# Tile-0 merge phase: sample-row merge placed on GpSimd, prompt rows only on VectorE, and the x load for tile 1 split into row blocks

A Trainium2 kernel in raw Bass, reviewed for correctness before it was run.

## The reference

~~~python
import jax, jax.numpy as jnp
from jax import lax
import numpy as np
D_MODEL = 1024
BATCH = 1
SEQ = 2048
DEPTH = 1
DEC_BATCH = 8
DEC_SEQ = 8
PAST_LEN = 2048
PAGE_SIZE = 128
CONV_DIM = 1024
CONV_WIDTH = 3
N_HEADS = 8
N_KV_HEADS = 2
HEAD_DIM = 128
ATT_DIM = N_HEADS * HEAD_DIM
N_IDX_HEADS = 8
IDX_DIM = 64
TOPK_MAX = 256
Q_BLOCK = 128
EPS = 1e-6
NEG_INF = -1e30
kernel_name = "gated_conv_dsa_parallel_hybrid_step"
def _proj_sizes():
    return (CONV_DIM, CONV_DIM, CONV_DIM, CONV_DIM,
            ATT_DIM, N_KV_HEADS * HEAD_DIM, N_KV_HEADS * HEAD_DIM,
            N_IDX_HEADS * IDX_DIM, IDX_DIM, N_IDX_HEADS, ATT_DIM,
            D_MODEL, D_MODEL)
def _split_proj(p):
    offs = np.cumsum(np.array(_proj_sizes()))[:-1].tolist()
    return jnp.split(p, offs, axis=-1)
def _rms(x, g):
    xf = x.astype(jnp.float32)
    xf = xf * lax.rsqrt(jnp.mean(xf * xf, axis=-1, keepdims=True) + EPS)
    return xf.astype(x.dtype) * g
def _adaln(x, c, norm_g, w_mod, b_mod):
    mod = jax.nn.silu(c) @ w_mod + b_mod
    shift, scale, gate = jnp.split(mod, 3, axis=-1)
    h = _rms(x, norm_g) * (1 + scale[:, None, :]) + shift[:, None, :]
    return h, gate[:, None, :]
def _short_conv(prev, u, conv_w):
    t = u.shape[1]
    buf = jnp.concatenate([prev.astype(u.dtype), u], axis=1)
    y = conv_w[0] * buf[:, 0:t]
    for j in range(1, CONV_WIDTH):
        y = y + conv_w[j] * buf[:, j:j + t]
    return y, buf[:, -(CONV_WIDTH - 1):]
def _index_scores(qi, wi, kidx):
    s = jnp.einsum('btid,bsd->btis', qi.astype(jnp.float32), kidx.astype(jnp.float32)) * (IDX_DIM ** -0.5)
    w = wi.astype(jnp.float32) * (N_IDX_HEADS ** -0.5)
    return jnp.einsum('btis,bti->bts', jax.nn.relu(s), w)
def _sparse_attend(q, k_sel, v_sel, valid):
    b, t = q.shape[:2]
    qg = q.reshape(b, t, N_KV_HEADS, N_HEADS // N_KV_HEADS, HEAD_DIM).astype(jnp.float32)
    logits = jnp.einsum('btkgd,btnkd->btkgn', qg, k_sel.astype(jnp.float32)) * (HEAD_DIM ** -0.5)
    logits = jnp.where(valid[:, :, None, None, :], logits, NEG_INF)
    p = jax.nn.softmax(logits, axis=-1)
    o = jnp.einsum('btkgn,btnkd->btkgd', p, v_sel.astype(jnp.float32))
    return o.reshape(b, t, ATT_DIM).astype(q.dtype)
def _gather_rows(a, idx):
    return jax.vmap(lambda ab, ib: ab[ib])(a, idx)
def _prompt_attention(q, qi, wi, k, v, kidx):
    b, s = q.shape[:2]
    topk = min(TOPK_MAX, s // 4)
    nb = s // Q_BLOCK
    key_pos = jnp.arange(s)
    def blk(args):
        qb, qib, wib, pos = args
        sc = _index_scores(qib, wib, kidx)
        sc = jnp.where(key_pos[None, None, :] <= pos[None, :, None], sc, NEG_INF)
        _, idx = lax.top_k(sc, topk)
        valid = idx <= pos[None, :, None]
        return _sparse_attend(qb, _gather_rows(k, idx), _gather_rows(v, idx), valid)
    def to_blocks(a):
        return jnp.moveaxis(a.reshape((b, nb, Q_BLOCK) + a.shape[2:]), 1, 0)
    out = lax.map(blk, (to_blocks(q), to_blocks(qi), to_blocks(wi),
                        jnp.arange(s).reshape(nb, Q_BLOCK)))
    return jnp.moveaxis(out, 0, 1).reshape(b, s, ATT_DIM)
def _sample_attention(q, qi, wi, k_new, v_new, kidx_new, pool_k, pool_v, pool_kidx, page_table):
    db, t = q.shape[:2]
    n_pages = page_table.shape[1]
    page = pool_k.shape[1]
    past = n_pages * page
    total = past + t
    topk = min(TOPK_MAX, total // 4)
    kidx_past = pool_kidx[page_table].reshape(db, past, IDX_DIM)
    kidx_all = jnp.concatenate([kidx_past.astype(kidx_new.dtype), kidx_new], axis=1)
    qpos = past + jnp.arange(t)
    sc = _index_scores(qi, wi, kidx_all)
    sc = jnp.where(jnp.arange(total)[None, None, :] <= qpos[None, :, None], sc, NEG_INF)
    _, idx = lax.top_k(sc, topk)
    valid = idx <= qpos[None, :, None]
    in_past = idx < past
    pidx = jnp.minimum(idx, past - 1)
    phys = jax.vmap(lambda pt, i: pt[i])(page_table, pidx // page)
    off = pidx % page
    nidx = jnp.clip(idx - past, 0, t - 1)
    def pick(pool, new):
        old = pool[phys, off]
        cur = _gather_rows(new, nidx)
        return jnp.where(in_past[..., None, None], old.astype(new.dtype), cur)
    return _sparse_attend(q, pick(pool_k, k_new), pick(pool_v, v_new), valid)
def _layer(x, c, conv_prev, attend, norm_g, w_mod, b_mod, w_in, conv_w, q_norm, k_norm, w_pa, w_pb, w_out):
    b, t, _ = x.shape
    h, gate = _adaln(x, c, norm_g, w_mod, b_mod)
    (u_h, u_b, u_c, z_a, q, k, v, qi, ki, wi, z_b, g_a, g_b) = _split_proj(h @ w_in)
    q = _rms(q.reshape(b, t, N_HEADS, HEAD_DIM), q_norm)
    k = _rms(k.reshape(b, t, N_KV_HEADS, HEAD_DIM), k_norm)
    v = v.reshape(b, t, N_KV_HEADS, HEAD_DIM)
    qi = qi.reshape(b, t, N_IDX_HEADS, IDX_DIM)
    conv_out, conv_state = _short_conv(conv_prev, u_c * u_h, conv_w)
    branch_a = (u_b * conv_out) * jax.nn.silu(z_a)
    branch_b = attend(q, qi, wi, k, v, ki) * jax.nn.silu(z_b)
    merged = jax.nn.sigmoid(g_a) * (branch_a @ w_pa) + jax.nn.sigmoid(g_b) * (branch_b @ w_pb)
    y = x + gate * (merged @ w_out)
    return y, k, v, ki, conv_state
def setup_inputs(seed: int = 0) -> dict:
    key = jax.random.key(seed)
    ks = jax.random.split(key, 24)
    f32 = jnp.float32
    n_pages = PAST_LEN // PAGE_SIZE
    n_used = DEC_BATCH * n_pages
    n_phys = n_used + max(1, n_used // 4)
    p_cols = int(sum(_proj_sizes()))
    page_table = jax.random.permutation(ks[0], n_phys)[:n_used].reshape(DEC_BATCH, n_pages).astype(jnp.int32)
    nrm = lambda k, shape, s: jax.random.normal(k, shape, f32) * s
    return {
        "x_prompt": nrm(ks[1], (BATCH, SEQ, D_MODEL), 1.0),
        "x_sample": nrm(ks[2], (DEC_BATCH, DEC_SEQ, D_MODEL), 1.0),
        "c_prompt": nrm(ks[3], (BATCH, D_MODEL), 1.0),
        "c_sample": nrm(ks[4], (DEC_BATCH, D_MODEL), 1.0),
        "cache_k": nrm(ks[5], (DEPTH, n_phys, PAGE_SIZE, N_KV_HEADS, HEAD_DIM), 1.0),
        "cache_v": nrm(ks[6], (DEPTH, n_phys, PAGE_SIZE, N_KV_HEADS, HEAD_DIM), 1.0),
        "cache_kidx": nrm(ks[7], (DEPTH, n_phys, PAGE_SIZE, IDX_DIM), 1.0),
        "state_conv": nrm(ks[8], (DEPTH, DEC_BATCH, CONV_WIDTH - 1, CONV_DIM), 1.0),
        "page_table": page_table,
        "norm_g": 1.0 + nrm(ks[9], (DEPTH, D_MODEL), 0.05),
        "w_mod": nrm(ks[10], (DEPTH, D_MODEL, 3 * D_MODEL), 0.5 * D_MODEL ** -0.5),
        "b_mod": nrm(ks[11], (DEPTH, 3 * D_MODEL), 0.02),
        "w_in": nrm(ks[12], (DEPTH, D_MODEL, p_cols), D_MODEL ** -0.5),
        "conv_w": nrm(ks[13], (DEPTH, CONV_WIDTH, CONV_DIM), CONV_WIDTH ** -0.5),
        "q_norm": 1.0 + nrm(ks[14], (DEPTH, HEAD_DIM), 0.05),
        "k_norm": 1.0 + nrm(ks[15], (DEPTH, HEAD_DIM), 0.05),
        "w_proj_a": nrm(ks[16], (DEPTH, CONV_DIM, D_MODEL), CONV_DIM ** -0.5),
        "w_proj_b": nrm(ks[17], (DEPTH, ATT_DIM, D_MODEL), ATT_DIM ** -0.5),
        "w_out": nrm(ks[18], (DEPTH, D_MODEL, D_MODEL), D_MODEL ** -0.5),
    }
def reference(x_prompt, x_sample, c_prompt, c_sample, cache_k, cache_v, cache_kidx, state_conv, page_table,
              norm_g, w_mod, b_mod, w_in, conv_w, q_norm, k_norm, w_proj_a, w_proj_b, w_out):
    yp, ys = x_prompt, x_sample
    kp, vp, kip, cp = [], [], [], []
    kss, vss, kis, css = [], [], [], []
    for l in range(DEPTH):
        wl = (norm_g[l], w_mod[l], b_mod[l], w_in[l], conv_w[l], q_norm[l], k_norm[l],
              w_proj_a[l], w_proj_b[l], w_out[l])
        prev0 = jnp.zeros((yp.shape[0], CONV_WIDTH - 1, CONV_DIM), yp.dtype)
        yp, k1, v1, ki1, c1 = _layer(yp, c_prompt, prev0, _prompt_attention, *wl)
        kp.append(k1); vp.append(v1); kip.append(ki1); cp.append(c1)
        pk, pv, pki = cache_k[l], cache_v[l], cache_kidx[l]
        def attend_s(q, qi, wi, k, v, ki, pk=pk, pv=pv, pki=pki):
            return _sample_attention(q, qi, wi, k, v, ki, pk, pv, pki, page_table)
        ys, k2, v2, ki2, c2 = _layer(ys, c_sample, state_conv[l], attend_s, *wl)
        kss.append(k2); vss.append(v2); kis.append(ki2); css.append(c2)
    return (yp, ys, jnp.stack(kp), jnp.stack(vp), jnp.stack(kip), jnp.stack(cp),
            jnp.stack(kss), jnp.stack(vss), jnp.stack(kis), jnp.stack(css))
_drawn_inputs = setup_inputs
def setup_inputs(seed=0):
    import zlib
    import numpy as np
    out = dict(_drawn_inputs(seed))
    spreads = {}
    factors = {'cache_k': 6.474, 'cache_v': 5.188, 'cache_kidx': 5.534, 'q_norm': 8.0}
    for name, (base, spread) in spreads.items():
        noise = np.random.default_rng([zlib.crc32(name.encode()), seed]).standard_normal(out[name].shape)
        drawn = base * np.exp(spread * noise) if base else spread * noise
        out[name] = __import__('jax').numpy.asarray(drawn.astype(out[name].dtype))
    for name, factor in factors.items():
        out[name] = (out[name] * factor).astype(out[name].dtype)
    return out
~~~

## The kernel before

This version passed the check below.

Parts that the change does not touch are left out, as marked.

~~~python
from contextlib import ExitStack
import numpy as np
import concourse.bass as bass
from concourse import mybir
F32, F32R = mybir.dt.float32, mybir.dt.float32r
BF16, F16 = mybir.dt.bfloat16, mybir.dt.float16
U32, I32 = mybir.dt.uint32, mybir.dt.int32
ALU = mybir.AluOpType
ACT = mybir.ActivationFunctionType
AX_X = mybir.AxisListType.X
P = 128
D = 1024
SEQ = 2048
NSEQ, NNEW = 8, 8
PAGE = 128
NPAGES = 16
PAST = NPAGES * PAGE
RUN = PAST // P
PER_PAGE = PAGE // RUN
HEADS, KV, HD = 8, 2, 128
IH, ID = 8, 64
TOPK = 256
EPS = 1e-6
NEG = -1e30
TILE = 512
TILES = SEQ // TILE
BLOCKS = TILE // P
KC = D // P
NS = NSEQ * NNEW
STEPS = 28
SIZES = [("uh", 1024), ("ub", 1024), ("uc", 1024), ("za", 1024), ("q", 1024), ("k", 256), ("v", 256),
         ("qi", 512), ("ki", 64), ("wi", 8), ("zb", 1024), ("ga", 1024), ("gb", 1024)]
OFFSET = {}
# ... lines 34 to 37 left out
PROJ_A = [("ki", 0)] + [("qi", i) for i in range(IH // 2)] + [("q", h) for h in range(HEADS)] \
    + [("k", h) for h in range(KV)] + [("v", h) for h in range(KV)]
PROJ_B = [(n, f) for f in range(KC) for n in ("uh", "uc", "ub", "za")] \
    + [(n, f) for f in range(KC) for n in ("ga", "pa")] \
    + [("gb", f) for f in range(KC)] + [("zb", f) for f in range(KC)]
OUT_B = [("pb", f) for f in range(KC)]
OUT_Y = [("wo", f) for f in range(KC)]
GEMMS = [(t, n, f) for t in range(TILES) for n, f in PROJ_A + PROJ_B + OUT_B + OUT_Y]
WEIGHTS = len(GEMMS) // TILES
def parts(t):
    return ("P", "S") if t == 0 else ("P",)
PRODUCTS = [(j, p) for j, (t, n, f) in enumerate(GEMMS) for p in parts(t)]
PBANK = {jp: i % 4 for i, jp in enumerate(PRODUCTS)}
# ... lines 51 to 61 left out
def program(nc, ins, outs, plan):
    known = bool(plan)
    ctx = ExitStack()
    def signal(name, by=1):
        return Signal(ctx.enter_context(nc.semaphore(name)), plan.setdefault(name, {}), known, by)
# ... lines 67 to 83 left out
    KT = at("KT", [P, KV, SEQ], F32, rKT)
    V = at("V", [P, SEQ // P, KV * HD], F32, rV)
    KIH = at("KIH", [P, SEQ], F32R, rKH)
    KIL = at("KIL", [P, SEQ], F32R, rKL)
    HTH = at("HTH", [P, KC, TILE], F32R, rH)
    HTL = at("HTL", [P, KC, TILE], F32R, rH + 16384)
    LP = [at("LP0", [P, 2, 2, TILE], F32, rM)] + [at("LP", [P, 2, 2, SEQ], F32, rH)] * (TILES - 1)
    BBH = at("BBH", [P, KC, TILE], F32R, rH)
    BBL = at("BBL", [P, KC, TILE], F32R, rH + 16384)
    WR = [at(f"WR{i}", [P, KC, P], F32, rW + 8192 * i) for i in range(3)]
    WLH = [at(f"WLH{i}", [P, 2, KC, P], F32R, rW + 8192 * i) for i in range(3)]
    WL, WH = ([a[:, part] for a in WLH] for part in range(2))
    XN = at("XN", [P, BLOCKS, D], F32, rB)
    SQ = [at(f"SQ{i}", [P, TILE], F32, rB + 2048 * i) for i in range(2)]
    RS = [at(f"RS{i}", [P, TILE], F32, rB + 2048 * (2 + i)) for i in range(2)]
    QO = [at(f"QO{i}", [P, TILE], F32, rB + 2048 * (4 + i)) for i in range(2)]
    KO = [at(f"KO{i}", [P, BLOCKS, P], F32, a) for i, a in enumerate((rB + 2048 * 6, rB + 24576))]
    KIO = at("KIO", [P, BLOCKS, ID], F32, rB + 2048 * 7)
    AS = at("AS", [P, 4, TILE], F32, rB + 16384)
    QSQ = [at(f"QSQ{i}", [P, TILE], F32, rB + 24576 + 2048 * i) for i in range(4)]
    BAH = at("BAH", [P, KC, TILE], F32R, rB)
    BAL = at("BAL", [P, KC, TILE], F32R, rB + 16384)
    SZB = at("SZB", [P, KC, TILE], F32, rB)
    GB = at("GB", [P, KC, TILE], F32, rB + 16384)
    KLOW = at("KLOW", [P, KV, SEQ], F32R, rKT)
    KHIGH = at("KHIGH", [P, KV, SEQ], F32R, rB + 16384)
    XR = [at(f"XR{i}", [P, BLOCKS, P], F32, rB + 16384 + 2048 * i) for i in range(2)]
    GROW = at("GROW", [P, D], F32, rB + 20480)
    XY = at("XY", [P, 2, 2, TILE], F32, rB + 24576)
    YO = [at(f"YO{i}", [P, BLOCKS, P], F32, rB + 20480 + 2048 * i) for i in range(2)]
    QI = at("QI", [P, IH, TILE], F32R, rM)
    BB = at("BB", [P, HEADS, TILE], F32, rM)
    SC = at("SC", [P, BLOCKS, SEQ], F32, rS)
    MGH = at("MGH", [P, KC, TILE], F32R, rS)
    MGL = at("MGL", [P, KC, TILE], F32R, rS + 16384)
    MW = [at(f"MW{i}", [P, KC, TILE], F32, a) for i, a in enumerate((rS, rS + 16384, rB + 16384, rKT))]
    MCHUNKS = 3 * D // TILE
    MORDER = [0, 2, 1, 3, 4, 5]
    mod_place = lambda q: MORDER.index(q)
    rU = region(4 * (TILE + 2))
    U = at("U", [P, TILE + 2], F32, rU)
    rT = region(5 * 2048)
    T = [at(f"T{i}", [P, TILE], F32, rT + 2048 * i) for i in range(5)]
    QU = [at(f"QU{i}", [P, 2, P], F32, rT + 3 * 2048 + 2048 * i) for i in range(2)]
    QLOW = [at(f"QLOW{i}", [P, 2, P], F32R, rT + 3 * 2048 + 2048 * i) for i in range(2)]
    QHIGH = [at(f"QHIGH{i}", [P, 2, P], F32R, rT + 3 * 2048 + 1024 + 2048 * i) for i in range(2)]
    rJ = region(4224)
    JUNK = at("JUNK", [P, PAST + NS], BF16, rJ)
    RB = [at(f"RB{i}", [P, 256], F32, rJ + 1024 * i) for i in range(2)]
    OB = [at(f"OB{i}", [P, 256], F32, rJ + 2048 + 1024 * i) for i in range(2)]
    rGT = region(2 * TILE)
    GT = at("GT", [P, TILE], F16, rGT)
    BD = own("BD", [P, TILE], F16)
    ident = own("ident", [P, P])
    ones = own("ones", [P, P])
    COL = own("COL", [P, 58])
    MOD = own("MOD", [P, 24, 9])
    AM = own("AM", [P, KC, 9])
    WI = own("WI", [P, BLOCKS, IH])
    RQ = own("RQ", [P, BLOCKS, HEADS])
    HALO = own("HALO", [P, KC, 2])
    SMALL = own("SMALL", [P, 96])
    PFX = own("PFX", [P, TILE])
    MROW = [PFX, T[1]]
    HIN = [[T[3][:, :], T[4][:, :], T[2][:, :], U[:, 0:TILE]]] + [[T[3][:, :], T[4][:, :]]] * (TILES - 1)
# ... lines 149 to 152 left out
    EPSC = small(20, 1)
    LO, HI, MID, CNT, NEED, ABS = (small(24 + 6 * i, 5) for i in range(6))
    PM = small(60, 16).rearrange("p (u h c) -> p u h c", u=2, h=2)
    NM = small(76, 4).rearrange("p (u h) -> p u h", u=2)
    SUM = small(80, 4).rearrange("p (u h) -> p u h", u=2)
    RIN = small(84, 4).rearrange("p (u h) -> p u h", u=2)
    TAKEN = own("TAKEN", [P, 5])
# ... lines 160 to 162 left out
    WIDE = (TILE + NS) // 2
    FIRST = {what: [at(f"{what}0{x}", [P, KC, 2, WIDE], F32R, a + 2 * KC * WIDE * 4 * x) for x in range(2)]
             for what, a in (("H", rH - 4096), ("BA", rB), ("BB", rH - 4096), ("MG", rS - 4096))}
    LATER = {"H": (HTH, HTL), "BA": (BAH, BAL), "BB": (BBH, BBL), "MG": (MGH, MGL)}
    def part(t, what, x, k, p):
        if t:
            return LATER[what][x][:, k, :]
        return FIRST[what][x][:, k, :, 0:TILE // 2] if p == "P" else FIRST[what][x][:, k, :, TILE // 2:WIDE]
    def sample_part(what, x, ks=slice(0, KC)):
        return FIRST[what][x][:, ks, :, TILE // 2:WIDE]
    def paired(t, ap):
        return ap if t else ap.rearrange("p (e x) -> p e x", e=2)
    sSZB, sGB = at("sSZB", [P, KC, NS], F32, free_k[2]), at("sGB", [P, KC, NS], F32, free_k[5])
# ... lines 176 to 193 left out
    CO = at("CO", [2, D], F32, rM + 12288)
# ... lines 195 to 218 left out
    VR = at("VR", [P, SEQ // P, KV * HD], F32R, rV)
    VL_SLOT = lambda t, h: (t + 1 + h) % 3
    VL = [[at(f"VL{t}{h}", [P, 8, KV * HD], F32R, rW + 8192 * VL_SLOT(t, h)) for h in range(2)] for t in range(TILES)]
    VO = [at(f"VO{i}", [P, TILE], F32, rB + 24576 + 2048 * (1 + i)) for i in range(2)]
    VH0 = [at(f"VH0{i}", [P, TILE], F32R, rB + 24576 + 2048 * (1 + i)) for i in range(2)]
    VLO = [at(f"VLO{i}", [P, TILE], F32R, a) for i, a in enumerate((rB + 24576 + 2048 * 3, rB + 16384 + 2048 * 2))]
    VLO0 = [at(f"VLO0{i}", [P, TILE], F32R, a) for i, a in enumerate((rB + 24576 + 2048 * 3, rB + 24576))]
    PTH = [at(f"PTH{i}", [P, TILE], F32R, rT + 2048 * i) for i in range(3)]
    PTL = [at(f"PTL{i}", [P, TILE], F32R, a) for i, a in enumerate((rJ, rJ + 2048, rU))]
    R4R = [at(f"R4R{i}", [P, 4], F32R, rJ + 4096 + 32 * i) for i in range(2)]
    R4 = [r[:, :].bitcast(F32) for r in R4R]
    DG = at("DG", [P, 4, P], F32R, rKH + 6144)
    TB = [at(f"TB{i}", [P, 256], F32, rKL + 6144 + 1024 * i) for i in range(2)]
    PT = [[at(f"PT{i}", [P, TILE], F32, rM + 8192 + 2048 * i) for i in range(3)]] + [T[0:3]] * (TILES - 1)
    BBT = [SZB] + [BB] * (TILES - 1)
    ROWS = at("ROWS", [58, P], F32, rT)
    C9 = at("C9", [9, D], F32, rM + 4096)
    ST16 = at("ST16", [2 * NSEQ, D], F32, rM + 8192)
    SCT = at("SCT", [P, KC, 32], F32, rM + 12288)
    TABLE = own("TABLE", [P, NSEQ], I32)
    PIECE = own("PIECE", [P, 1], I32)
    TABLEF = own("TABLEF", [P, NSEQ])
    PIECEF = own("PIECEF", [P, 1])
    ROW = own("ROW", [P, NSEQ], U32)
    QROW = own("QROW", [P, 4, NSEQ], U32)
    QROWF = at("QROWF", [P, 4, NSEQ], F32, rGT)
    PS = ctx.enter_context(nc.psum_tensor("ps", [P, 8, TILE], F32))
# ... lines 246 to 251 left out
    RANGE, LOW = ps[7][:, 256:261], ps[7][:, 264:269]
    COUNTED = at("COUNTED", [P, SEQ], BF16, rKH)
    SIGNS = small(88, 1)
# ... lines 255 to 260 left out
    PAIRS = range(NSEQ // 2)
    GROUPS = [(e, kv) for e in range(2) for kv in range(KV)]
    PAGE_USES = [("k", 0, 0, 0), ("k", 0, 0, 1)]
# ... lines 264 to 270 left out
    LEAD = 5
    use_step = lambda what, u, c, e: 4 * u + c - 1 if what == "k" else 4 * u + c + 5
    PAGE_SLOT, PAGE_AHEAD, PAGE_STEP = [0, 1, 2, 3, 16, 17, 18], [None] * 7, [None] * 7
# ... lines 274 to 289 left out
    SAMPLE_ITEMS = NSEQ * 4 // 2
    sample_groups = lambda i: [divmod(n, 4) for n in (2 * i, 2 * i + 1)] if 0 <= i < SAMPLE_ITEMS else []
    SCORE_TURNS = {SAMPLE_ITEMS + 2: range(3), SAMPLE_ITEMS + 3: range(3, 5)}
    AFTER_PAGES = range(len(PROJ_A) + len(PROJ_B), len(PROJ_A) + len(PROJ_B) + 3)
# ... lines 294 to 340 left out
    q_scratch = nc.dram_tensor("q_scratch", [TILES, P, HEADS, TILE], F32).ap()
    gb_scratch = nc.dram_tensor("gb_scratch", [TILES, KC, P, TILE], F32).ap()
    ma_scratch = nc.dram_tensor("ma_scratch", [TILES, KC, P, TILE], F32).ap()
    vl_scratch = nc.dram_tensor("vl_scratch", [P, SEQ // P, KV * HD], F32).ap()
    g_scratch = nc.dram_tensor("g_scratch", [1, D], F32).ap()
    w_scratch = nc.dram_tensor("w_scratch", [WEIGHTS, P, 2 * KC * P], F32).ap()
# ... lines 347 to 358 left out
    UNITS = [(b, pr) for b in range(BLOCKS) for pr in range(HEADS // 2)]
    PT_USES = [(t, u, c) for t in range(TILES) for u, (b, pr) in enumerate(UNITS) for c in range((BLOCKS * t + b + 2) // 2)]
    PT_NUMBER = {use: n for n, use in enumerate(PT_USES)}
# ... lines 362 to 364 left out
    LAST_EXPS = {1: (0, 3), 2: (1, 3), 3: (1, 5)}
# ... lines 366 to 376 left out
    SEARCH_AFTER = {4 + 3 * (step // 2) + step % 2: step for step in range(STEPS)}
    mask_after = lambda t, i: i - (len(PROJ_B) - (4 if t == TILES - 1 else 6))
    NORMED = {"P": [i for i, (n, f) in enumerate(PROJ_A) if n == "k"],
              "S": [i for i, (n, f) in enumerate(PROJ_A) if n in ("k", "q")]}
    STAGED = {"P": [i for i, (n, f) in enumerate(PROJ_A) if n != "q"], "S": list(range(len(PROJ_A)))}
    STAGES = {"P": 4, "S": 8}
    stage = lambda i, p: (AS if p == "P" else sAS)[:, STAGED[p].index(i) % STAGES[p], :]
    quads = lambda i: [PROJ_A[i][1] // 4] if PROJ_A[i][0] == "q" and PROJ_A[i][1] % 4 == 3 else []
    SHARES = [{"q": 10, "k": 5, "v": 9}.get(n, 0) for n, f in PROJ_A]
    def index_share(t, i):
        units = [(b, h, c, n) for b in index_blocks(t) for h in range(IH) for c, n in pieces(width(BLOCKS * t + b))]
        m = len(units)
        return units[m * sum(SHARES[:i]) // sum(SHARES):m * sum(SHARES[:i + 1]) // sum(SHARES)]
    s3 = lambda ap: ap.rearrange("p (s t) -> p s t", s=NSEQ)
    merge_low_on_dve = lambda t, f, p: t == 0 and f >= KC - 2 and p == "P"
    mg_ready_at = lambda t, f, p: merged.at(t, f, p, "low") if merge_low_on_dve(t, f, p) else mg_ready.at(t, f, p)
    norm_at = lambda t: 4 if t else 2
    turn_after = lambda t: 3 if t else 2
    last_part = lambda t: parts(t)[-1]
    WO_FIRST = len(PROJ_A) + len(PROJ_B) + len(OUT_B)
    def out_bank(t, u):
        half, blk = divmod(u, BLOCKS)
        return 4 + blk if half else (PBANK[WEIGHTS * t + WO_FIRST - 1, "P"] + 1 + blk) % 4
    def rows_of(j):
        return WLH[j % 3][:, :, :, :].rearrange("p l k n -> p (l k n)").rearrange("p (f l x) -> p f l x", f=4, l=2)
    block = ctx.enter_context(nc.Block())
    @block.sync
    def _(sp):
# ... lines 405 to 432 left out
                sp.wait_ge(*w_split.at(j))
                sp.dma_start(w_scratch[j], WLH[j % 3][:, :, :, :].bitcast(F32).rearrange("p l k n -> p (l k n)")
                             ).then_inc(*w_out[j % 3].mark(j))
        def load_mw(q):
            place = mod_place(q)
            if place >= 4:
                sp.wait_ge(*mod_mm.at(MORDER[place - 4]))
            sp.dma_start(MW[place % 4][:, :, :], ins["w_mod"][0].rearrange("(k p) n -> p k n", p=P)[:, :, q * TILE:(q + 1) * TILE]
                         ).then_inc(*mw_in[place % 4].mark(q))
        def load_x(t):
            if t:
                sp.wait_ge(*attn_z.at(t - 1, UNITS[-1]))
                if t == 1:
                    for k in (KC - 2, KC - 1):
                        sp.wait_ge(*bb_ready_at(0, k, "P"))
                sp.dma_start(XN[:, :, :], ins["x_prompt"][0, t * TILE:(t + 1) * TILE].rearrange("(b p) d -> p b d", p=P)
                             ).then_inc(*x_in.mark(t, "P"))
            else:
                for b in range(BLOCKS):
                    sp.dma_start(XN[:, b, :], ins["x_prompt"][0, b * P:(b + 1) * P]).then_inc(*x_blk[b].mark())
                sp.dma_start(sXN[:, :], ins["x_sample"].rearrange("s t d -> (s t) d")).then_inc(*x_in.mark(t, "S"))
        load_x(0)
        for q in (0, 2):
            load_mw(q)
        load_w(0)
# ... lines 458 to 468 left out
        def store_a(t, i):
# ... lines 470 to 483 left out
            if n == "q":
                sp.wait_ge(*evac.at(t * WEIGHTS + i, "P"))
                sp.dma_start(q_scratch[t, :, f], QO[f % 2][:, :]).then_inc(*q_out[f % 2].mark(t, f))
            if t == 0 and n in ("k", "v") and f == 1:
# ... lines 488 to 517 left out
        def load_gate(t, f):
            sp.dma_start(GB[:, f, :], gb_scratch[t, f]).then_inc(*gb_in[f % 2].mark(t, f))
        def store_y(t, f):
            sp.wait_ge(*y_sum.at(t, f, "P"))
# ... lines 522 to 536 left out
        for t in range(TILES):
# ... lines 538 to 551 left out
            for i in range(len(PROJ_B)):
# ... lines 553 to 563 left out
                if t == 1 and i == KC:
                    sp.dma_start(g_scratch[0].rearrange("(f p) -> p f", p=P), MOD[:, 16:24, 0], allow_slow_non_contiguous=True
                                 ).then_inc(*s_out.mark("gate"))
                if j + 2 not in AFTER_PAGES:
                    store_w(j + 2)
# ... lines 569 to 576 left out
                if n == "gb":
                    sp.wait_ge(*evac.at(j - 1, "P"))
                    sp.dma_start(gb_scratch[t, f], GB[:, f, :]).then_inc(*gb_out.mark(t, f))
            for u in range(len(UNITS)):
                if u >= 2:
# ... lines 582 to 601 left out
            for f in range(KC):
                if f >= 2:
                    sp.wait_ge(*merged.at(t, f - 2, "P"))
                else:
                    sp.wait_ge(*pv.at(t, len(UNITS) - 1))
                    sp.wait_ge(*ma_out[f].at(t, KC - 2 + f))
                sp.dma_start(T[1 + f % 2][:, :], ma_scratch[t, f]).then_inc(*ma_in[f % 2].mark(t, f))
                if f >= 2:
                    load_gate(t, f)
                load_w(j + f + 3)
                if f == 0 and t + 1 < TILES:
                    load_x(t + 1)
                store_w(j + f + 2)
            for f in range(KC if t else 0):
                if f == 0:
                    sp.wait_ge(*merged.at(t, KC - 1, "P"))
                    load_rows(t, 0)
                    if t == 1:
                        sp.wait_ge(*s_out.at("gate"))
                    sp.dma_start(GROW[:, :], g_scratch[:, :].to_broadcast([P, D])).then_inc(*xr_in[1].mark(t, "gate"))
                load_w(j + KC + f + 3)
                if t == TILES - 1 and f == 2:
# ... lines 624 to 632 left out
            for f in range(KC):
                if f >= 2:
                    sp.wait_ge(*y_sum.at(t, f - 2, "P"))
                else:
                    sp.wait_ge(*merged.at(t, KC - 1, "P"))
                sp.dma_start(XR[f % 2][:, :, :], ins["x_prompt"][0, t * TILE:(t + 1) * TILE, f * P:(f + 1) * P]
                             .rearrange("(b p) d -> p b d", p=P)).then_inc(*xr_in[f % 2].mark(t, f))
                if t == 0 and f == 0:
                    sp.wait_ge(*bb_ready_at(t, KC - 1, "P"))
                    sp.dma_start(sXR[:, :], ins["x_sample"].rearrange("s t d -> (s t) d")).then_inc(*xs_in.mark())
                load_w(j + KC + f + 3)
                store_w(j + KC + f + 2)
# ... lines 645 to 660 left out
    def _(act):
# ... lines 662 to 671 left out
        for a, n, src in ((0, 8, row("norm_g")), (8, 24, row("b_mod")),
                          (32, 24, ins["conv_w"][0].rearrange("w (k p) -> (w k) p", p=P)),
                          (56, 1, ins["q_norm"]), (57, 1, ins["k_norm"])):
            act.dma_start(ROWS[a:a + n, :], src).then_inc(*rows_in.mark(a))
        act.dma_start(C9[0:1, :], ins["c_prompt"]).then_inc(*rows_in.mark("c0"))
        act.dma_start(C9[1:9, :], ins["c_sample"]).then_inc(*rows_in.mark("c1"))
        act.dma_start(ST16[:, :], ins["state_conv"][0].rearrange("s w d -> (s w) d")).then_inc(*rows_in.mark("all"))
        act.wait_ge(*rows_in.at("all"))
        act.activation(C9[:, :], C9[:, :], ACT.Silu).then_inc(*silu_c.mark())
        def norm(t):
            if t:
                act.wait_ge(*x_in.at(t, "P"))
            for b in range(BLOCKS - 1):
                if t == 0:
                    act.wait_ge(*x_blk[b].at())
                link(act.activation(JUNK[:, 0:D], XN[:, b, :], ACT.Square, accum_out=SS[:, b:b + 1]))
            b = BLOCKS - 1
            if t == 0:
                act.wait_ge(*x_blk[b].at())
            act.activation(JUNK[:, 0:D], XN[:, b, :], ACT.Square, accum_out=SS[:, b:b + 1]).then_inc(*sumsq.mark(t, "P"))
            if t == 0:
                act.wait_ge(*sumsq.at(t, "P"))
                act.wait_ge(*x_in.at(t, "S"))
                act.activation(JUNK[0:NS, 0:D], sXN[:, :], ACT.Square, accum_out=NEED[0:NS, 0:1]).then_inc(*sumsq.mark(t, "S"))
            for p in parts(t):
# ... lines 697 to 715 left out
        def evac_a(t, i, j):
            n, f = PROJ_A[i]
            for p in parts(t):
# ... lines 719 to 728 left out
                if n == "q" and p == "P":
# ... lines 730 to 734 left out
                    elif t and f == 0:
                        act.wait_ge(*k_out.at(t - 1, 1))
                        act.wait_ge(*vl_out.at(t - 1, 1))
                    act.activation(paired(t, QSQ[f % 4][:, :]), src, ACT.Square).then_inc(*evac.mark(j, p))
                    continue
                at_ = STAGED[p].index(i)
                if at_ >= STAGES[p]:
                    act.wait_ge(*a_done.at(t, STAGED[p][at_ - STAGES[p]], p))
                if i in NORMED[p]:
# ... lines 744 to 747 left out
                    sq = (SQ if p == "P" else sSQ)[q % 2][:, :]
                    act.activation(paired(t, sq), src, ACT.Square).then_inc(*evac.mark(j, p))
                else:
                    act.activation(paired(t, stage(i, p)), src, ACT.Copy).then_inc(*evac.mark(j, p))
        def root_a(t, i):
            for p in parts(t):
# ... lines 754 to 790 left out
        def branch_high(f):
            for p in parts(t):
# ... lines 793 to 799 left out
                x = (T if p == "P" else sT)[0][:, :]
                act.activation(part(t, "BA", 0, f, p), paired(t, x), ACT.Copy).then_inc(*ba_high.mark(t, f, p))
        def evac_b(t, i, j):
            n, f = PROJ_B[i]
            for p in parts(t):
# ... lines 805 to 832 left out
                else:
                    dst, func = (GB if p == "P" else sGB)[:, f, :], ACT.Sigmoid
                act.activation(paired(t, dst), src, func).then_inc(*evac.mark(j, p))
        def duplicate(s):
            if s < NSEQ:
# ... lines 838 to 988 left out
        def attn_high(t, ks):
            for k in ks:
                act.wait_ge(*attn_z.at(t, (BLOCKS - 1, k // 2)))
                if k == 0:
                    act.wait_ge(*(pv.at(t, len(UNITS) - 2) if t else s_pv.at(PAIRS[-1], 3)))
                act.activation(part(t, "BB", 0, k, "P"), paired(t, BBT[t][:, k, :]), ACT.Copy).then_inc(*bb_high.mark(t, k, "P"))
        def evac_c(t, n, f, j):
            for p in parts(t):
                src = product_of(j, p)
                act.wait_ge(*product.at(j, p))
                if n == "pb":
                    if f >= 2:
                        act.wait_ge(*mg_ready_at(t, f - 2, p))
                    act.activation(paired(t, (T if p == "P" else sT)[3 + f % 2][:, :]), src, ACT.Copy).then_inc(*evac.mark(j, p))
                elif p == "P":
                    if f >= 2:
                        act.wait_ge(*y_t.at(t, f - 2, p))
                    act.activation(paired(t, T[1 + f % 2][:, :]), src, ACT.Copy, scale=MOD[:, 16 + f, 0:1]).then_inc(*evac.mark(j, p))
                else:
                    if f >= 2:
                        act.wait_ge(*y_t.at(t, f - 2, p))
                    act.activation(paired(t, sYT[f % 2][:, :]), src, ACT.Copy).then_inc(*evac.mark(j, p))
        def conv_rows():
            act.wait_ge(*conv_t.at("P"))
# ... lines 1013 to 1087 left out
    def _(pe):
# ... lines 1089 to 1574 left out
        FIRST_HALF, SECOND_HALF = range(KC // 2), range(KC // 2, KC)
# ... lines 1576 to 1670 left out
    def _(dve):
# ... lines 1672 to 1749 left out
        def modulate(t, steps):
            for k in steps:
                dve.wait_ge(*x_mod.at(t, k))
                if t and k == 0:
                    dve.wait_ge(*product.at(len(GEMMS) // TILES * t - KC - 1, last_part(t - 1)))
                dve.tensor_copy(part(t, "H", 0, k, "P"), paired(t, h_in(t, k))).then_inc(*h_high.mark(t, k, "P"))
                if h_low_on_dve(t, k):
                    dve.wait_ge(*h_high.at(t, k, "P"))
                    dve.tensor_tensor(part(t, "H", 1, k, "P"), paired(t, h_in(t, k)), part(t, "H", 0, k, "P").bitcast(F32), ALU.subtract
                                      ).then_inc(*h_ready_dve.mark(t, k, "P"))
        def item_a(t, i, j):
            n, f = PROJ_A[i]
            for p in parts(t):
# ... lines 1763 to 1768 left out
                if n == "ki":
                    dve.wait_ge(*evac.at(j, p))
                    hi, lo = (KIH, KIL) if prompt else (sKIH, sKIL)
                    cols = [slice(t * TILE, (t + 1) * TILE)] if prompt else [slice(0, NS), slice(NS, 2 * NS)]
# ... lines 1773 to 1819 left out
                else:
                    dve.wait_ge(*evac.at(j, p))
                    hi = (T[0] if prompt else sT[1])[:, 0:m]
                    q = QI if prompt else sQI
# ... lines 1824 to 1863 left out
        def weigh(t, i):
            keys = t and i >= 2 and PROJ_A[i - 2][0] == "k"
            share = index_share(t, i)
            for place, (blk, h, c, n) in enumerate(share):
# ... lines 1868 to 1873 left out
                if h == 0:
                    dve.tensor_scalar(dst, x, w, None, ALU.mult).then_inc(*scored.mark(r))
                else:
                    dve.wait_ge(*scored.at(r - len(pieces(width(BLOCKS * t + blk)))))
                    dve.scalar_tensor_tensor(dst, x, w, dst, ALU.mult, ALU.add).then_inc(*scored.mark(r))
                if keys and place < 4:
                    key_quarter_normed(t, i - 2, place)
# ... lines 1881 to 1883 left out
        def sample_index():
            def weigh_pages(s, c):
# ... lines 1886 to 1891 left out
                dve.tensor_reduce(sST[:, 4 * c:4 * c + 4, s * NNEW:(s + 1) * NNEW],
                                  rl.rearrange("p (g h t) -> p g t h", g=4, h=IH), AX_X, ALU.add).then_inc(*s_sum.mark(s, c))
            for s in range(NSEQ):
                for c in range(4):
# ... lines 1896 to 2019 left out
        def sample_scale(u):
            dve.wait_ge(*s_pv.at(u, 3))
            dve.tensor_scalar(RB[0][:, 0:P], ps[7][:, 0:P], sRIN[:, u % 2:u % 2 + 1], None, ALU.mult).then_inc(*s_scaled.mark(u))
        def sample_put(u):
            dve.wait_ge(*s_turned.at(u))
# ... lines 2025 to 2035 left out
        def both_attentions():
            dve.wait_ge(*gate_mul.at(0, KC - 1, "P"))
            dve.wait_ge(*evac.at(len(PROJ_A) + len(PROJ_B) - 1, "S"))
            sample_keys_copy(0, 0, 1)
            sample_keys_copy(0, 0, 3)
# ... lines 2041 to 2099 left out
        def finish(t, u):
# ... lines 2101 to 2110 left out
            dve.tensor_tensor(BBT[t][:, 2 * pr:2 * pr + 2, blk * P:(blk + 1) * P], right, gate, ALU.mult
                              ).then_inc(*attn_z.mark(t, UNITS[u]))
        def unit_sum(t, u):
            dve.wait_ge(*expd.at(t, u, 1))
            link(dve.reciprocal(RIN[:, u % 2, :], SUM[:, u % 2, :]))
            if t:
                link(dve.tensor_copy(R4R[u % 2][:, 0:2], RIN[:, u % 2, :]))
                dve.tensor_tensor(R4[u % 2][:, 2:4], RIN[:, u % 2, :], R4[u % 2][:, 0:2], ALU.subtract).then_inc(*scaled.mark(t, u))
        def attend(t):
            dve.wait_ge(*gate_mul.at(t, KC - 1, "P"))
            dve.wait_ge(*evac.at(len(GEMMS) // TILES * t + len(PROJ_A) + len(PROJ_B) - 1, last_part(t)))
            mask_logits(t, 0)
            for u in range(len(UNITS)):
# ... lines 2124 to 2140 left out
                    probabilities_low(t, u, c)
            attn_low(t, 1)
            finish(t, len(UNITS) - 1)
        def attn_low(t, k):
            if t:
                dve.wait_ge(*p_t.at(t, len(UNITS) - 1, last_over(t, k)))
            dve.wait_ge(*bb_high.at(t, k, "P"))
            dve.tensor_tensor(part(t, "BB", 1, k, "P"), paired(t, BBT[t][:, k, :]), part(t, "BB", 0, k, "P").bitcast(F32), ALU.subtract).then_inc(*bb_low_dve.mark(t, k, "P"))
        def merge(t, f, j):
            for p in parts(t):
                x = (T if p == "P" else sT)[3 + f % 2][:, :]
                gate = (GB if p == "P" else sGB)[:, f, :]
                dve.wait_ge(*evac.at(j, p))
                if p == "P":
                    dve.wait_ge(*gb_in[f % 2].at(t, f))
                link(dve.tensor_tensor(x, x, gate, ALU.mult))
                if p == "P":
                    dve.wait_ge(*ma_in[f % 2].at(t, f))
                link(dve.tensor_tensor(x, x, T[1 + f % 2][:, :] if p == "P" else sMA[:, f, :], ALU.add))
                dve.tensor_copy(part(t, "MG", 0, f, p), paired(t, x)).then_inc(*merged.mark(t, f, p))
                if merge_low_on_dve(t, f, p):
                    dve.wait_ge(*merged.at(t, f, p))
                    dve.tensor_tensor(part(t, "MG", 1, f, p), paired(t, x), part(t, "MG", 0, f, p).bitcast(F32), ALU.subtract
                                      ).then_inc(*merged.mark(t, f, p, "low"))
        def residual(t, f):
            for p in parts(t):
                dve.wait_ge(*y_t.at(t, f, p))
                b = bank("y", t, f, p)
                if p == "P":
                    dve.wait_ge(*xr_in[f % 2].at(t, f))
                    if f >= 2:
                        dve.wait_ge(*y_out[f % 2].at(t, f - 2))
                    dve.tensor_tensor(YO[f % 2][:, :, :].rearrange("p b d -> p (b d)"), ps[b][:, :],
                                      XR[f % 2][:, :, :].rearrange("p b d -> p (b d)"), ALU.add).then_inc(*y_sum.mark(t, f, p))
                else:
                    dve.wait_ge(*xs_in.at())
                    dve.tensor_tensor(sYO[:, f * P:(f + 1) * P], ps[b][0:NS, 0:P], sXR[:, f * P:(f + 1) * P], ALU.add
                                      ).then_inc(*y_sum.mark(t, f, p))
        def residual_rows(t, u):
# ... lines 2180 to 2184 left out
            if u == 0:
                dve.wait_ge(*xr_in[0].at(t, 0))
                dve.wait_ge(*xr_in[1].at(t, "gate"))
            elif half and blk % 2 == 0:
                dve.wait_ge(*xr_in[blk // 2].at(t, half))
            tmp, x = T[1 + blk % 2][:, :], XY[:, blk // 2, blk % 2, :]
            link(dve.tensor_tensor(tmp, ps[out_bank(t, u)][:, :], GROW[:, half * TILE:(half + 1) * TILE], ALU.mult))
            dve.tensor_tensor(x, tmp, x, ALU.add).then_inc(*y_sum.mark(t, u, "P"))
        def gate_sample(f, j):
            dve.wait_ge(*evac.at(j, "S"))
            dve.tensor_tensor(s3(sYT[f % 2][:, :]), s3(sYT[f % 2][:, :]),
                              MOD[:, 16 + f, 1:9].unsqueeze(2).to_broadcast([P, NSEQ, NNEW]), ALU.mult).then_inc(*gated.mark(f))
# ... lines 2197 to 2203 left out
        def gate_modulation(i):
            if i in (4, 5):
# ... lines 2206 to 2208 left out
                dve.tensor_tensor(MOD[:, f:f + 4, :], ps[bank("mod_t", q)][:, 0:P].rearrange("p (f r) -> p f r", r=32)[:, :, 0:9],
                                  COL[:, 8 + f:12 + f].unsqueeze(2).to_broadcast([P, 4, 9]), ALU.add).then_inc(*mod_ready.mark("gate", q))
            if i in (3, 4):
                modulation_row(i + 1)
# ... lines 2213 to 2267 left out
    def _(pool):
# ... lines 2269 to 2282 left out
        def gather(out, cache, s, sig):
            rows = cache.rearrange("n (c r) d -> (n c) (r d)", c=PER_PAGE)
            pool.indirect_dma_start(out, None, rows, bass.IndirectOffsetOnAxis(ap=ROW[:, s:s + 1], axis=0)).then_inc(*sig)
        def gather_index_keys(s):
            if s == 0:
# ... lines 2288 to 2335 left out
        def sample_h_low(h):
            ks = slice(4 * h, 4 * h + 4)
            pool.wait_ge(*h_high.at(0, "S", h))
            pool.tensor_tensor(sample_part("H", 1, ks), T[0][:, 4 * h * NS:4 * (h + 1) * NS].rearrange("p (k e x) -> p k e x", k=4, e=2),
                               sample_part("H", 0, ks).bitcast(F32), ALU.subtract).then_inc(*h_ready.mark(0, "S", h))
        def fill_future(t):
            for b in range(BLOCKS):
# ... lines 2343 to 2359 left out
        def conv_input(f, j):
            for p in parts(t):
                pool.wait_ge(*evac.at(j, p))
                if f:
                    pool.wait_ge(*taps.at(t, f - 1, p))
# ... lines 2365 to 2372 left out
        def convolve(f, j):
            for p in parts(t):
# ... lines 2375 to 2378 left out
                link(pool.tensor_tensor(x[0], x[0], x[3], ALU.mult))
                pool.wait_ge(*evac.at(j, p))
                pool.tensor_tensor(x[0], x[0], x[4], ALU.mult).then_inc(*conv.mark(t, f, p))
        def value_halves(t, f):
# ... lines 2383 to 2385 left out
            link(pool.tensor_copy(place, four(VO[f][:, :])))
            pool.tensor_tensor(four(VLO[f][:, :]), four(VO[f][:, :]), place.bitcast(F32), ALU.subtract).then_inc(*v_low.mark(t, f))
        def first_value_halves(f):
            if f == 0:
                pool.wait_ge(*pv.at(0, len(UNITS) - 1))
                pool.wait_ge(*v_out.at(0, 1))
                pool.wait_ge(*merged.at(0, KC - 1, "P"))
            two = lambda ap: ap.rearrange("p (b d) -> p b d", b=2)
            whole, high = V[:, 2 * f:2 * f + 2, :], two(VH0[f][:, :])
            link(pool.tensor_copy(high, whole))
            link(pool.tensor_tensor(two(VLO0[f][:, :]), whole, high.bitcast(F32), ALU.subtract))
            pool.tensor_copy(VR[:, 2 * f:2 * f + 2, :], high.bitcast(F32)).then_inc(*v_low.mark(0, f))
        def diagonals(t, u):
            pool.wait_ge(*scaled.at(t, u))
# ... lines 2400 to 2414 left out
        def gate_a(f, j):
            for p in parts(t):
                pool.wait_ge(*evac.at(j, p))
                tt = T if p == "P" else sT
                g, x = tt[1 + f % 2][:, :], tt[3 + f % 2][:, :]
                pool.tensor_tensor(x if p == "P" else sMA[:, f, :], x, g, ALU.mult).then_inc(*gate_mul.mark(t, f, p))
        def key_low(t, f):
            kv, cols = key_quarter(t, f)
# ... lines 2423 to 2437 left out
        def sample_low(t):
            pool.wait_ge(*bb_high.at(t, 0, "S"))
            pool.tensor_tensor(sample_part("BB", 1), sBB[:, :, :].rearrange("p k (e x) -> p k e x", e=2),
                               sample_part("BB", 0).bitcast(F32), ALU.subtract).then_inc(*bb_low_pool.mark(t, 0, "S"))
        def attn_low(t, k):
            if t:
                pool.wait_ge(*p_t.at(t, len(UNITS) - 1, last_over(t, k)))
            pool.wait_ge(*bb_high.at(t, k, "P"))
            pool.tensor_tensor(part(t, "BB", 1, k, "P"), paired(t, BBT[t][:, k, :]), part(t, "BB", 0, k, "P").bitcast(F32), ALU.subtract).then_inc(*bb_low_pool.mark(t, k, "P"))
        def merge_low(t, f):
            for p in parts(t):
                if merge_low_on_dve(t, f, p):
                    continue
                pool.wait_ge(*merged.at(t, f, p))
                x = (T if p == "P" else sT)[3 + f % 2][:, :]
                pool.tensor_tensor(part(t, "MG", 1, f, p), paired(t, x), part(t, "MG", 0, f, p).bitcast(F32), ALU.subtract).then_inc(*mg_ready.mark(t, f, p))
        pool.wait_ge(*prep_c.at("state"))
        pool.wait_ge(*constants_v.at("halo"))
        for h in range(2):
            split_low(h)
            sample_h_low(h)
            h_low(0, 4 * h)
            h_low(0, 4 * h + 2)
        for t in range(TILES):
            j = len(GEMMS) // TILES * t
# ... lines 2463 to 2502 left out
                    if u == len(UNITS) - 2 and t + 1 < TILES:
                        whole_keys(t, 1)
                    diagonals(t, u)
                    if u == len(UNITS) - 3 and t + 1 < TILES:
                        whole_keys(t, 0)
            if t:
                for k in (0, 2, 4, 6):
                    attn_low(t, k)
            for f in range(KC):
                split_low(j + 2)
                if f:
                    merge_low(t, f - 1)
                j += 1
            merge_low(t, KC - 1)
            for f in range(KC):
                split_low(j + 2)
                if t + 1 < TILES:
                    h_low(t + 1, f)
                if t == 0 and f in (2, 4):
                    first_value_halves(f // 2 - 1)
                j += 1
    ctx.close()
_INS = ["x_prompt", "x_sample", "c_prompt", "c_sample", "cache_k", "cache_v", "cache_kidx", "state_conv", "page_table",
        "norm_g", "w_mod", "b_mod", "w_in", "conv_w", "q_norm", "k_norm", "w_proj_a", "w_proj_b", "w_out"]
_OUTS = [("y_prompt", (1, SEQ, D)), ("y_sample", (NSEQ, NNEW, D)), ("k_prompt", (1, 1, SEQ, KV, HD)),
# ... lines 2528 to 2530 left out
def declare(nc, arrays):
    ins = {n: nc.dram_tensor("in_" + n, a.shape, mybir.dt.from_np(a.dtype), kind="ExternalInput").ap() for n, a in arrays.items()}
    outs = {n: nc.dram_tensor("out_" + n, shape, F32, kind="ExternalOutput").ap() for n, shape in _OUTS}
# ... lines 2534 to 2546 left out
~~~

## The change

The change evens out the merge phase of the first tile, the only tile that carries sample rows beside the prompt rows. VectorE keeps the prompt part of `merge`, and GpSimd takes the whole sample part: gate multiply, add of branch A, and the high and low F32R halves. The 2 MB load of x for tile 1 becomes four 128-row DMAs spread over merge steps 0 to 3, so that they alternate with the weight, gate and scratch transfers on the SP queue. The norm of tile 1 moves to step 4 to match the later arrival.

~~~diff
--- before.py
+++ after.py
@@ -389,9 +389,9 @@
         return units[m * sum(SHARES[:i]) // sum(SHARES):m * sum(SHARES[:i + 1]) // sum(SHARES)]
     s3 = lambda ap: ap.rearrange("p (s t) -> p s t", s=NSEQ)
     merge_low_on_dve = lambda t, f, p: t == 0 and f >= KC - 2 and p == "P"
     mg_ready_at = lambda t, f, p: merged.at(t, f, p, "low") if merge_low_on_dve(t, f, p) else mg_ready.at(t, f, p)
-    norm_at = lambda t: 4 if t else 2
+    norm_at = lambda t: 4
     turn_after = lambda t: 3 if t else 2
     last_part = lambda t: parts(t)[-1]
     WO_FIRST = len(PROJ_A) + len(PROJ_B) + len(OUT_B)
     def out_bank(t, u):
@@ -438,14 +438,18 @@
             if place >= 4:
                 sp.wait_ge(*mod_mm.at(MORDER[place - 4]))
             sp.dma_start(MW[place % 4][:, :, :], ins["w_mod"][0].rearrange("(k p) n -> p k n", p=P)[:, :, q * TILE:(q + 1) * TILE]
                          ).then_inc(*mw_in[place % 4].mark(q))
-        def load_x(t):
-            if t:
-                sp.wait_ge(*attn_z.at(t - 1, UNITS[-1]))
-                if t == 1:
+        def load_x(t, b=None):
+            if t == 1:
+                if b == 0:
+                    sp.wait_ge(*attn_z.at(t - 1, UNITS[-1]))
                     for k in (KC - 2, KC - 1):
                         sp.wait_ge(*bb_ready_at(0, k, "P"))
+                r = t * TILE + b * P
+                sp.dma_start(XN[:, b, :], ins["x_prompt"][0, r:r + P]).then_inc(*x_in.mark(t, "P", b))
+            elif t:
+                sp.wait_ge(*attn_z.at(t - 1, UNITS[-1]))
                 sp.dma_start(XN[:, :, :], ins["x_prompt"][0, t * TILE:(t + 1) * TILE].rearrange("(b p) d -> p b d", p=P)
                              ).then_inc(*x_in.mark(t, "P"))
             else:
                 for b in range(BLOCKS):
@@ -608,9 +612,11 @@
                 sp.dma_start(T[1 + f % 2][:, :], ma_scratch[t, f]).then_inc(*ma_in[f % 2].mark(t, f))
                 if f >= 2:
                     load_gate(t, f)
                 load_w(j + f + 3)
-                if f == 0 and t + 1 < TILES:
+                if t == 0 and f < BLOCKS:
+                    load_x(1, f)
+                if t and f == 0 and t + 1 < TILES:
                     load_x(t + 1)
                 store_w(j + f + 2)
             for f in range(KC if t else 0):
                 if f == 0:
@@ -679,9 +685,9 @@
         act.wait_ge(*rows_in.at("all"))
         act.activation(C9[:, :], C9[:, :], ACT.Silu).then_inc(*silu_c.mark())
         def norm(t):
             if t:
-                act.wait_ge(*x_in.at(t, "P"))
+                act.wait_ge(*(x_in.at(t, "P", BLOCKS - 1) if t == 1 else x_in.at(t, "P")))
             for b in range(BLOCKS - 1):
                 if t == 0:
                     act.wait_ge(*x_blk[b].at())
                 link(act.activation(JUNK[:, 0:D], XN[:, b, :], ACT.Square, accum_out=SS[:, b:b + 1]))
@@ -2146,23 +2152,19 @@
                 dve.wait_ge(*p_t.at(t, len(UNITS) - 1, last_over(t, k)))
             dve.wait_ge(*bb_high.at(t, k, "P"))
             dve.tensor_tensor(part(t, "BB", 1, k, "P"), paired(t, BBT[t][:, k, :]), part(t, "BB", 0, k, "P").bitcast(F32), ALU.subtract).then_inc(*bb_low_dve.mark(t, k, "P"))
         def merge(t, f, j):
-            for p in parts(t):
-                x = (T if p == "P" else sT)[3 + f % 2][:, :]
-                gate = (GB if p == "P" else sGB)[:, f, :]
-                dve.wait_ge(*evac.at(j, p))
-                if p == "P":
-                    dve.wait_ge(*gb_in[f % 2].at(t, f))
-                link(dve.tensor_tensor(x, x, gate, ALU.mult))
-                if p == "P":
-                    dve.wait_ge(*ma_in[f % 2].at(t, f))
-                link(dve.tensor_tensor(x, x, T[1 + f % 2][:, :] if p == "P" else sMA[:, f, :], ALU.add))
-                dve.tensor_copy(part(t, "MG", 0, f, p), paired(t, x)).then_inc(*merged.mark(t, f, p))
-                if merge_low_on_dve(t, f, p):
-                    dve.wait_ge(*merged.at(t, f, p))
-                    dve.tensor_tensor(part(t, "MG", 1, f, p), paired(t, x), part(t, "MG", 0, f, p).bitcast(F32), ALU.subtract
-                                      ).then_inc(*merged.mark(t, f, p, "low"))
+            p, x = "P", T[3 + f % 2][:, :]
+            dve.wait_ge(*evac.at(j, p))
+            dve.wait_ge(*gb_in[f % 2].at(t, f))
+            link(dve.tensor_tensor(x, x, GB[:, f, :], ALU.mult))
+            dve.wait_ge(*ma_in[f % 2].at(t, f))
+            link(dve.tensor_tensor(x, x, T[1 + f % 2][:, :], ALU.add))
+            dve.tensor_copy(part(t, "MG", 0, f, p), paired(t, x)).then_inc(*merged.mark(t, f, p))
+            if merge_low_on_dve(t, f, p):
+                dve.wait_ge(*merged.at(t, f, p))
+                dve.tensor_tensor(part(t, "MG", 1, f, p), paired(t, x), part(t, "MG", 0, f, p).bitcast(F32), ALU.subtract
+                                  ).then_inc(*merged.mark(t, f, p, "low"))
         def residual(t, f):
             for p in parts(t):
                 dve.wait_ge(*y_t.at(t, f, p))
                 b = bank("y", t, f, p)
@@ -2443,15 +2445,21 @@
             if t:
                 pool.wait_ge(*p_t.at(t, len(UNITS) - 1, last_over(t, k)))
             pool.wait_ge(*bb_high.at(t, k, "P"))
             pool.tensor_tensor(part(t, "BB", 1, k, "P"), paired(t, BBT[t][:, k, :]), part(t, "BB", 0, k, "P").bitcast(F32), ALU.subtract).then_inc(*bb_low_pool.mark(t, k, "P"))
+        def merge_sample(f, j):
+            x, high = sT[3 + f % 2][:, :], part(0, "MG", 0, f, "S")
+            pool.wait_ge(*evac.at(j, "S"))
+            link(pool.tensor_tensor(x, x, sGB[:, f, :], ALU.mult))
+            link(pool.tensor_tensor(x, x, sMA[:, f, :], ALU.add))
+            link(pool.tensor_copy(high, paired(0, x)))
+            pool.tensor_tensor(part(0, "MG", 1, f, "S"), paired(0, x), high.bitcast(F32), ALU.subtract).then_inc(*mg_ready.mark(0, f, "S"))
         def merge_low(t, f):
-            for p in parts(t):
-                if merge_low_on_dve(t, f, p):
-                    continue
-                pool.wait_ge(*merged.at(t, f, p))
-                x = (T if p == "P" else sT)[3 + f % 2][:, :]
-                pool.tensor_tensor(part(t, "MG", 1, f, p), paired(t, x), part(t, "MG", 0, f, p).bitcast(F32), ALU.subtract).then_inc(*mg_ready.mark(t, f, p))
+            if merge_low_on_dve(t, f, "P"):
+                return
+            pool.wait_ge(*merged.at(t, f, "P"))
+            pool.tensor_tensor(part(t, "MG", 1, f, "P"), paired(t, T[3 + f % 2][:, :]), part(t, "MG", 0, f, "P").bitcast(F32), ALU.subtract
+                               ).then_inc(*mg_ready.mark(t, f, "P"))
         pool.wait_ge(*prep_c.at("state"))
         pool.wait_ge(*constants_v.at("halo"))
         for h in range(2):
             split_low(h)
@@ -2508,12 +2516,16 @@
             if t:
                 for k in (0, 2, 4, 6):
                     attn_low(t, k)
             for f in range(KC):
+                if t == 0 and f:
+                    merge_sample(f - 1, j - 1)
                 split_low(j + 2)
                 if f:
                     merge_low(t, f - 1)
                 j += 1
+            if t == 0:
+                merge_sample(KC - 1, j - 1)
             merge_low(t, KC - 1)
             for f in range(KC):
                 split_low(j + 2)
                 if t + 1 < TILES:
~~~

## The check

The check is the build for the chip, then a run in the instruction-level simulator with its race detector on. The run must end, and the outputs must be finite and agree with the reference within bounds. The ways it can end:

A. it passes
B. a data race: two accesses to the same memory (SBUF, PSUM or DRAM) that nothing orders, a PSUM bank conflict among them
C. a semaphore race: a wait that different increments can meet, or an increment or clear that is not ordered with a wait and can change what the wait sees
D. deadlock or hang: instructions wait on each other for ever, whether the build finds the cycle, the simulator stops, or the run times out
E. NaN or inf turns up in an output or on the way
F. wrong values: finite, but they differ from the reference by more than the check allows
G. a read of memory that was never written or still holds another tile's data, or an access out of bounds
H. the build refuses the kernel: no space, an operand or instruction that the hardware rules do not allow, or a check of the builder such as low-precision accumulation
I. the chip stops the program with an error

## The review, before the run

**x load for tile 1.** `XN` occupies rB..rB+16384, which holds `SZB` (`BBT[0]`) during tile 0.
- The waits on `attn_z` and on `bb_ready_at(0, 6 and 7, "P")` now run only at `b == 0`. Blocks 1–3 follow on the same SP queue, so they inherit them.
- Rows `r = 512 + 128*b` go to `XN[:, b, :]`, the same layout as before.
- Gate loads start at rB+16384, so they do not overlap.

**`x_in` counts.** The sample load of tile 0 brings it to 16, and the four blocks to 32, 48, 64 and 80. The only visible wait on the four blocks is `x_in.at(t, "P", BLOCKS - 1)`, which is 80. Four DMAs in flight can reach 80 only when all have landed. No partial value is awaited, and tile 2's load follows `attn_z(1, last)`. `rows_in` already uses this pattern.

**Norm at step 4.** The call site is not shown. The shift from 2 to 4 makes sense if it lies in the merge loop, since block 3 is issued at SP step 3.
- SP step 3 needs `merged(0,1)`, the weight slot freed by product pb3, and before that `store_w(pb4)`.
- `store_w(pb4)` needs GpSimd step 2, which needs `evac(pb1,"S")`.
- pb3 needs its banks back from pb1; with two products per GEMM and four banks, that is reuse after two GEMMs.
- None of this needs ScalarE step 4, so there is no cycle.

**`merge_sample` order.**
- `j - 1` is right: `j` is the current pb GEMM inside the loop, and one past the last after it.
- `split_low(pb f+2)` now waits behind `evac(pb f-1,"S")`. That evacuation needs the split of pb f-1 (GpSimd step f-3) and `mg_ready(f-3)` (step f-2). Both are earlier in GpSimd order, so there is no deadlock.

**Reads in `merge_sample`.**
- `sT[3+f%2]` and `sGB` are written by ScalarE, and `evac.at(j,"S")` covers both.
- `sMA` is GpSimd's own earlier write in `gate_a`. The wait on `evac(pb,"S")` goes back through the PE to `bb_low_pool(0,0,"S")`, which GpSimd issued after `gate_a`.
- The four steps are joined by `link`, including the high half before the subtraction.

**Reuse of `sT`.** ScalarE's evac of pb f+2 waits on `mg_ready_at(t, f, "S")`. The mark now sits on the last GpSimd instruction that reads x. `merge_low_on_dve` is false for "S", so the key is always `mg_ready`.

**Writes to MG.** The sample columns are 256:288 of each half and VectorE's prompt columns are 0:256, so they are disjoint. The storage overlays `SC` and `PT[0][2]`. The last mask and pv uses are upstream of product pb0, hence of `evac(pb0,"S")`.

**Counts.** `mg_ready` is still incremented by GpSimd alone: S0, P0, …, S5, P5, S6, S7. `merged` now carries only prompt marks, from VectorE alone. Every visible `merged.at` names "P". Tiles 1–3 behave as before.

**Later overwrites of `sMA`, `sGB` and `sT`.** Tile-1 products come after the first wo sample product, which reads all of MG's sample part. The old wait on `merged(0,7,"P")` never covered sample step 7, so no SP load could have relied on it for a whole buffer.

**Shapes and numerics.** `paired(0, x)` is [128, 2, 32], equal to the MG slice. All operands are in SBUF, as GpSimd needs. F32→F32R copy and subtract on GpSimd already appear in `first_value_halves`. The arithmetic is unchanged.

**Least trust.** Omitted code could still ask for `merged.at(0, k, "S")` or `x_in.at(1, "P")`, keys no longer marked. The PE wait before wo is the likeliest place. The `mg_ready_at` helper suggests the PE waits on the low half, which implies the high one. After that comes the unseen placement of `norm`: in the wo loop, step 4 could block.

A 0.84, B 0.05, C 0.01, D 0.04, E 0.005, F 0.015, G 0.01, H 0.025, I 0.005

Forecast: A

## The result

The version passed the check. It also gave the right result on a Trainium2 chip.

## Which parts matter

Each of these was run through the same check:

- the change without its part at lines 2150 to 2164 (from `for p in parts(t):`) of the kernel before: failed with a data race ("RaceCondition: Single-core race (core 0) / READ(sT3_157) without proper synchronization with prior op WRITE(sT3_157) which is Pool instruction #363, but this READ is only synchronized with Pool instructions through #360. / Prior Instruction I-35817 :  PL TensorTensor wait:S[pool_step]>=69 out=[dt.float32@sT3_157_set:[[64, 128], [1, 64]]] in=[dt.float32@sT3_157_set:[[64, 128], [1, 64]], dt.float32@sMA_141_set:[[512, 128], [1, 64]]] op=AluOpType.add  update:S[pool_step]++1")

## Why

The sample merge has exactly one owner in the new version. VectorE's `merge` handles only the prompt rows (`p, x = "P", T[3 + f % 2][:, :]`), and GpSimd's `merge_sample` performs every merge step on `sT[3 + f % 2]`.

**The run with a part left out.** That run kept the old VectorE loop over `parts(t)` beside the new `merge_sample`. It failed with a data race: a READ of `sT3_157` was not ordered after Pool instruction #363. The printed write takes `sT3` and `sMA` and writes `sT3`, which matches `link(pool.tensor_tensor(x, x, sMA[:, f, :], ALU.add))`. The message does not name the reading engine. The old loop explains it, because VectorE's sample pass read the same `x` after waiting only on `evac.at(j, p)`, and that wait does not order it after GpSimd's in-place update. Removing the sample pass from VectorE is therefore a necessary half of the move.

**Inside `merge_sample`.** `pool.wait_ge(*evac.at(j, "S"))` comes before the first read of `x`. The multiply, the add and the high copy are each joined by `link`. In the tool message the add waits on `pool_step` and increments it, so the chain is a real semaphore chain. The subtraction reads `high` after that copy and then marks `mg_ready`. Dropping the last link would leave no semaphore wait between the high copy and the subtraction that reads it (not run).

**Reuse of `sT`.** For `f >= 2` ScalarE's `evac_c` waits on `mg_ready_at(t, f - 2, p)`. For "S" this is always `mg_ready`, marked, as before the change, by GpSimd's subtraction, the last reader of `x`. GpSimd alone marks it, in the order S0, P0, …, S5, P5, S6, S7.

**The index `j - 1`.** GpSimd's step f first runs `merge_sample(f - 1, j - 1)`, then `split_low(j + 2)`, then `merge_low(t, f - 1)`. The evacuation it awaits, of `pb` f-1, needs `mg_ready` of f-3, marked at GpSimd step f-2, which is earlier in its queue. The last call stands after the loop, where `j` already names the first `wo` product. With `j` there, GpSimd would wait for the evacuation of a product that reads the MG sample part this very call completes, which is a cycle (not run).

**The split x load.** The four blocks are issued at SP steps 0 to 3. The hazard waits stand at `b == 0`, and the later blocks follow in the same queue. All four share `x_in`, so only the full count is safe. `norm(1)` waits for `x_in.at(t, "P", BLOCKS - 1)` before touching any block. Tile 0, which starts block by block, has separate `x_blk[b]` signals. Waiting per block on the shared `x_in` would let increments of a later DMA satisfy an earlier wait (not run). The DMA page of the Trainium skill says an intermediate value does not tell which bytes have landed.

**What is not settled.** The split load and `norm_at` were not tested alone. The call site of `norm`, the PE's waits before `wo` and the address of `sT` are not printed. Their safety rests on the passing run. No timing is shown.

## On a chip

The version also gave the right result on a Trainium2 chip, so the simulator's pass was borne out there, though nothing shown says how many runs or what timing. On GpSimd reading its own earlier results, the Trainium skill's GPSIMD page says consecutive Pool instructions are no barrier between cores. In `merge_sample` each step stays on the same partitions and the steps are linked, as the code shows.

## The review in hindsight

The forecast was right. The deciding steps were that `mg_ready` is marked by GpSimd alone with the mark on the last reader of `x`, and that the evacuations awaited through `j - 1` need from GpSimd work that lies earlier in its queue. The check of the `x_in` total, 80 only when all four blocks have landed, also holds.

One step gives too short a reason: "The old wait on `merged(0,7,"P")` never covered sample step 7, so no SP load could have relied on it for a whole buffer." In the old VectorE order that mark came after VectorE's sample step 6. By the index `3 + f % 2`, step 6 is the last step that uses `sT[3]`, so step 7 alone does not settle that buffer. The conclusion still holds for it: the old `merge_low` on GpSimd also read `sT[3]` for the low half of step 6, and nothing printed orders the prompt mark after that read.

## What to carry to other kernels

When in-place work moves from one engine to another, check that the old engine's copy is gone. In the run that kept both, the simulator reported a race, because a wait on the common producer does not order two consumers that rewrite the buffer. Check too that every reuse wait now points at a mark set by the new last reader, or at one that can come only after that read is complete. When one DMA is split into several on one semaphore, wait for the full count before using any piece, and check that no later DMA on that semaphore can add to the count by then, or give each piece its own semaphore.
